# A change to a kernel

A Trainium2 kernel in Tile for eight cores. Each change is traced through the code before it is run; then its result is given, and at the end why.

## The inputs

From the reference program:

~~~python
D_MODEL = 1024
BATCH = 1
SEQ = 512
DEPTH = 2
CHUNK = 64
N_MEM = 256
SB_HEADS = 8
SB_HEAD_DIM = 64
SB_WIDTH = SB_HEADS * SB_HEAD_DIM
SB_BLOCK = 128
CV_WIDTH = D_MODEL // 2
CV_KERNEL = 31
SC_WIDTH = D_MODEL // 2
SC_KERNEL = 3
N_BRANCH = 3
OFF_SB = 0
OFF_CV = OFF_SB + 3 * SB_WIDTH
OFF_SC = OFF_CV + 2 * CV_WIDTH
OFF_GATE = OFF_SC + 3 * SC_WIDTH
IN_WIDTH = OFF_GATE + N_BRANCH * D_MODEL
XA_HEADS = 4
XA_HEAD_DIM = D_MODEL // XA_HEADS
PEER_HEADS = 8
N_KEYS = 128
N_EXPERTS = N_KEYS * N_KEYS
PEER_KEY_DIM = 128
PEER_TOPK = 16
PEER_BLOCK = 128
kernel_name = "hybrid_sb_conformer_shortconv_peer_block"
_drawn_inputs = setup_float32
def setup_float32(seed: int = 0) -> dict:
    key = jax.random.key(0)
    ks = jax.random.split(key, 24)
    f32 = jnp.float32
    nrm = lambda k, shape, s: jax.random.normal(k, shape, f32) * s
    gain = lambda k, shape: 1.0 + 0.01 * jax.random.normal(k, shape, f32)
    L, D = DEPTH, D_MODEL
    return {
        "x": jax.random.normal(ks[0], (BATCH, SEQ, D), f32),
        "mem": jax.random.normal(ks[1], (BATCH, N_MEM, D), f32),
        "norm_mix_g": gain(ks[2], (L, D)),
        "w_in": nrm(ks[3], (L, D, IN_WIDTH), D ** -0.5),
        "conv_dw_w": nrm(ks[4], (L, CV_KERNEL, CV_WIDTH), CV_KERNEL ** -0.5),
        "conv_dw_b": nrm(ks[5], (L, CV_WIDTH), 0.01),
        "conv_ln_g": gain(ks[6], (L, CV_WIDTH)),
        "conv_ln_b": nrm(ks[7], (L, CV_WIDTH), 0.01),
        "sc_w": nrm(ks[8], (L, SC_KERNEL, SC_WIDTH), SC_KERNEL ** -0.5),
        "w_branch": nrm(ks[9], (L, N_BRANCH, SB_WIDTH, D), SB_WIDTH ** -0.5),
        "b_gate": nrm(ks[10], (L, N_BRANCH * D), 0.01),
        "w_out": nrm(ks[11], (L, D, D), D ** -0.5),
        "norm_xa_g": gain(ks[12], (L, D)),
        "norm_mem_g": gain(ks[13], (L, D)),
        "xa_wq": nrm(ks[14], (L, D, D), D ** -0.5),
        "xa_wkv": nrm(ks[15], (L, D, 2 * D), D ** -0.5),
        "xa_wo": nrm(ks[16], (L, D, D), D ** -0.5),
        "norm_ffn_g": gain(ks[17], (L, D)),
        "peer_wq": nrm(ks[18], (L, D, PEER_HEADS * 2 * PEER_KEY_DIM), D ** -0.5),
        "peer_keys": nrm(ks[19], (L, PEER_HEADS, 2, N_KEYS, PEER_KEY_DIM), PEER_KEY_DIM ** -0.5),
        "peer_u": nrm(ks[20], (L, N_EXPERTS, D), D ** -0.5),
        "peer_v": nrm(ks[21], (L, N_EXPERTS, D), PEER_HEADS ** -0.5),
        "final_g": gain(ks[22], (D,)),
    }
def setup_float32(seed=0):
    import zlib
    import numpy as np
    out = dict(_drawn_inputs(seed))
    spreads = {}
    factors = {'conv_ln_g': 3.082,
     'conv_ln_b': 3.306,
     'b_gate': 3.616,
     'norm_xa_g': 5.547,
     'norm_mem_g': 4.755,
     'final_g': 31.926,
     'norm_ffn_g': 3.615}
    for name, (base, spread) in spreads.items():
        noise = np.random.default_rng([zlib.crc32(name.encode()), seed]).standard_normal(out[name].shape)
        drawn = base * np.exp(spread * noise) if base else spread * noise
        out[name] = __import__('jax').numpy.asarray(drawn.astype(out[name].dtype))
    for name, factor in factors.items():
        out[name] = (out[name] * factor).astype(out[name].dtype)
    return out
def setup_inputs():
    return {k: jnp.asarray(v).astype(jnp.bfloat16) for k, v in setup_float32(0).items()}
~~~

## The kernel

This version passes the check below. Parts that the changes do not touch are left out, as marked.

~~~python
import contextlib
import ml_dtypes
import numpy as np
from concourse import bass, mybir
from concourse.kernels.custom_comms.mesh import (
    tile_mesh_allgather_device,
    tile_mesh_alltoall_device,
    tile_mesh_reducescatter_device,
)
F32 = mybir.dt.float32
BF = mybir.dt.bfloat16
I32 = mybir.dt.int32
FH = mybir.dt.float16
ALU = mybir.AluOpType
AF = mybir.ActivationFunctionType
AX = mybir.AxisListType
RG = [list(range(8))]
T8 = ("core_a", "core_b", "hbm")
DUMP = None
def input_shard_spec():
    return {
        "x": (None, T8, None),
        "conv_dw_w": (None, None, T8),
        "conv_dw_b": (None, T8),
        "sc_w": (None, None, T8),
        "peer_u": (None, T8, None),
        "peer_v": (None, T8, None),
    }
def kernel(tc, ins, outs):
    nc = tc.nc
    V, S, G, PE, SY = nc.vector, nc.scalar, nc.gpsimd, nc.tensor, nc.sync
    es = contextlib.ExitStack()
    with es:
        sb = es.enter_context(tc.tile_pool(name="sb", bufs=1))
        pp = es.enter_context(tc.tile_pool(name="pp", bufs=1, space=bass.MemoryType.PSUM))
        def T(shape, dt, tag, bufs=None):
            return sb.tile(shape, dt, name=tag, tag=tag, bufs=bufs)
        NB = {"ps": 2, "z": 4, "tp": 2}
        def PS(shape=(128, 512), dt=F32, tag="ps", bufs=None):
            return pp.tile(list(shape), dt, name=tag, tag=tag, bufs=NB[tag])
        DEP = mybir.DependencyInfo(mybir.DependencyClass.Sync, mybir.DependencyReason.DATA)
        ORD = mybir.DependencyInfo(mybir.DependencyClass.NoSync, mybir.DependencyReason.DATA)
        flight = []
        gates = []
        def ld(out, in_, depth=3):
            i = SY.dma_start(out=out, in_=in_).ins
            if flight:
                tc.add_manual_dep(i, flight[-1].name, ORD, reason="order")
            if len(flight) >= depth:
                tc.add_manual_dep(i, flight[-depth].name, DEP, reason="pace")
            for g in gates:
                tc.add_manual_dep(i, g.name, DEP, reason="gate")
            gates.clear()
            flight.append(i)
        @contextlib.contextmanager
        def after(*insts):
            with contextlib.ExitStack() as st:
                for i in insts:
                    if i is not None:
                        st.enter_context(tc.issue_after(i.ins))
                yield
        def gate(i):
            gates.append(i.ins)
        def dump(name, ap):
            if DUMP is not None:
                d = nc.dram_tensor("dbg_" + name, list(ap.shape), ap.dtype, kind="ExternalOutput")
                nc.sync.dma_start(out=d[tuple(slice(None) for _ in ap.shape)], in_=ap)
        def bc(ap, shape):
            return ap.to_broadcast(list(shape))
        i128 = np.arange(128)
        lt = (i128[:, None] < i128[None, :]).astype(np.float32)
# ... lines 72 to 90 left out
        xin = T([64, 1024], BF, "f2", 3)
        SY.dma_start(out=xin[:, :], in_=ins["x"][0, :, :])
        cons = T([128, 1032], BF, "cons")
        S.dma_start(out=cons[:, :], in_=cst_d[:, :])
        ident, ntri, nones, mask01, mbias, onesD, onesC, ones2 = (cons[:, 128 * i:128 * i + 128] for i in range(8))
        ones2 = ones2[0:2, :]
        mixrow = T([16, 128], BF, "scb")
        SY.dma_start(out=mixrow[:, :], in_=ins["norm_mix_g"][:, :].rearrange("l (k p) -> (l k) p", p=128))
        identh = T([128, 128], FH, "identh")
        iota_i = T([128, 128], I32, "iota_i")
# ... lines 101 to 104 left out
        MAGIC = float(0x5F1FFFF9)
        RC = 0.703952253
        def add_eps(ps, which):
            PE.matmul(ps, lhsT=ones2, rhs=bc(cons[0:2, 1024 + which:1025 + which], (2, ps.shape[-1])), start=False, stop=True)
        def rsq(out, m):
            y = T([128, 64], F32, "rsy")
            t = T([128, 64], F32, "rst")
            n = out.shape[-1]
            rsq2(out, m, y[:, 0:n], t[:, 0:n])
        def rsq2(out, m, y, t):
            V.tensor_scalar(y.bitcast(I32), m.bitcast(I32), -0.5, MAGIC, ALU.mult, ALU.add)
            V.tensor_tensor(t, y, y, ALU.mult)
            V.scalar_tensor_tensor(t, t, -1.0, m, ALU.mult, ALU.mult)
            V.scalar_tensor_tensor(y, t, 2.38924456, y, ALU.add, ALU.mult)
            V.tensor_tensor(t, y, y, ALU.mult)
            V.scalar_tensor_tensor(t, t, -0.5 * RC ** 3, m, ALU.mult, ALU.mult)
            return V.scalar_tensor_tensor(out, t, 1.5 * RC, y, ALU.add, ALU.mult)
        prow = T([78, 128], BF, "cand")
        r = 0
        prow_at = {}
        for nm, rows in (("norm_xa_g", 16), ("norm_mem_g", 16), ("norm_ffn_g", 16),
                         ("conv_ln_g", 8), ("conv_ln_b", 8), ("b_gate", 6), ("final_g", 8)):
            src = ins[nm]
            if nm == "final_g":
                v = src[:].rearrange("(k p) -> k p", p=128)
# ... lines 130 to 135 left out
        crow = T([70, 64], BF, "ccode")
        G.dma_start(out=crow[0:62, :], in_=ins["conv_dw_w"][:, :, :].rearrange("l k c -> (l k) c"))
        G.dma_start(out=crow[62:68, :], in_=ins["sc_w"][:, :, :].rearrange("l k c -> (l k) c"))
        G.dma_start(out=crow[68:70, :], in_=ins["conv_dw_b"][:, :])
        pid = SY.partition_id()
        r = prow_at["b_gate"]
        for l in range(2):
            SY.dma_start(out=prow[r + 3 * l:r + 3 * l + 3, :],
                         in_=ins["b_gate"][l, :].rearrange("(n c) -> n c", c=1024)[:, bass.ds(pid * 128, 128)])
        def load_wm(l):
            wm = T([128, 8, 512], BF, "wm")
            wsrc = ins["w_in"][l, :, 0:4096].rearrange("(k p) (g c) -> k p g c", p=128, c=512)
            for k in range(8):
                ld(out=wm[:, k, :].rearrange("p (g c) -> p g c", c=64),
                             in_=wsrc[k][:, :, bass.ds(pid * 64, 64)], depth=4)
            return wm
        def load_wg(l):
            wg = T([128, 8, 384], BF, "wg")
            wsrc = ins["w_in"][l, :, 4096:7168].rearrange("(k p) c -> p k c", p=128)
            for n in (2, 1, 0):
                ld(out=wg[:, :, n * 128:n * 128 + 128], in_=wsrc[:, :, bass.ds(pid * 128 + 1024 * n, 128)])
            return wg
        def load_sq(src, tag, parts=4):
            w = T([128, 8, 1024], BF, tag)
            v = src.rearrange("(k p) c -> p k c", p=128)
            st = 8 // parts
            for i in range(parts):
                ld(out=w[:, i * st:(i + 1) * st, :], in_=v[:, i * st:(i + 1) * st, :])
            return w
        def load_rows(dram, l, g, tag):
            t = T([128, 4, 1024], BF, tag)
            v = dram[l, g * 512:(g + 1) * 512, :].rearrange("(a p) d -> p a d", p=128)
            for h in range(2):
                ld(out=t[:, 2 * h:2 * h + 2, :], in_=v[:, 2 * h:2 * h + 2, :])
            return t
        W = {}
        def load_first(l):
            W["wm", l] = load_wm(l)
            W["wg", l] = load_wg(l)
        def load_mix(l):
            wb = ins["w_branch"]
            w01 = T([128, 8, 1024], BF, "R0")
            w2 = T([128, 4, 1024], BF, "R1")
            for n in (2, 1, 0):
                dst = w2[:, :, :] if n == 2 else w01[:, n * 4:n * 4 + 4, :]
                for h in range(2):
                    ld(out=dst[:, 2 * h:2 * h + 2, :],
                       in_=wb[l, n, :, :].rearrange("(a p) d -> p a d", p=128)[:, 2 * h:2 * h + 2, :])
                if n == 1 and l == 0:
                    wkv_load()
                if n == 2 and l == 1:
                    W["wout", l] = load_sq(ins["w_out"][l, :, :], "R2")
            W["wbr", l] = (w01, w2)
            if l == 0:
                W["wout", l] = load_sq(ins["w_out"][l, :, :], "R2")
        def load_xa(l):
            W["wq", l] = load_sq(ins["xa_wq"][l, :, :], "R3")
            W["wo", l] = load_sq(ins["xa_wo"][l, :, :], "R4")
        MEM = {}
        def mem_load():
            mbuf = T([128, 4096], BF, "UT0")
            mraw = mbuf[:, 0:2048].rearrange("p (a d) -> p a d", a=2)
            ld(out=mraw, in_=ins["mem"][0, :, :].rearrange("(a p) d -> p a d", p=128))
            MEM["m"] = (mraw, mbuf[:, 2048:4096].bitcast(F32).rearrange("p (b n) -> p b n", b=4))
        mem_load()
        W["wm", 0] = load_wm(0)
# ... lines 202 to 209 left out
        def params():
            V.tensor_copy(identh[:, :], ident)
            pt = PS([128, 78], BF, "tp")
            PE.transpose(pt[:, :], prow[:, :], ident[0:78, 0:78])
            V.tensor_copy(pcol[:, :], pt[:, :])
            a0 = prow_at["conv_ln_g"]
            V.tensor_scalar(hcol[:, :], pcol[:, a0:a0 + 22], 0.5, None, ALU.mult)
        def conv_params():
            V.tensor_tensor(I2[:, :], ident[:, 0:64], ident[:, 64:128], ALU.add)
            pt = PS([128, 70], BF, "tp")
            for h in range(2):
                PE.transpose(pt[64 * h:64 * h + 64, :], crow[:, :], ident[0:70, 0:70])
            V.tensor_copy(ccol[:, :], pt[:, :])
        def gcol(nm, l):
            if nm == "norm_mix_g":
                return mixg[:, 8 * l:8 * l + 8]
            o = prow_at[nm] + 8 * l
            return pcol[:, o:o + 8]
        def build_diag(l):
            w2 = T([128, 18], F32, "w2")
# ... lines 230 to 237 left out
            V.tensor_tensor(dg[:, :, :], bc(I2[:, :].unsqueeze(1), (128, 18, 64)),
                            bc(w2[:, :].unsqueeze(2), (128, 18, 64)), ALU.mult)
            return dg
        hT = T([128, 8, 64], F32, "hT")
        px = PS([128, 8, 64], BF, "tp")
# ... lines 243 to 251 left out
            V.tensor_tensor(hg[:, :, :], hT[:, :, :], bc(gc.unsqueeze(2), (128, 8, 64)), ALU.mult)
            ms = PS([128, 64])
            for k in range(8):
                PE.matmul(ms[:, :], lhsT=onesD, rhs=sq[:, k, :], start=k == 0, stop=False)
            add_eps(ms[:, :], 0)
            mse = T([128, 64], F32, "mse", 2)
            rsq(mse[:, :], ms[:, :])
            mb = bc(mse[:, :].unsqueeze(1), (128, 8, 64))
            r2 = V.tensor_tensor(out, hg[:, :, :], mb, ALU.mult)
            if lo is not None:
                V.tensor_tensor(hg[:, :, :], hg[:, :, :], mb, ALU.mult)
                V.tensor_tensor(lo, hg[:, :, :], out, ALU.subtract)
            W["rms"] = (r1, r2)
        KVs = T([128, 2, 3, 256], FH, "KVs")
        def wkv_load():
            wkv = T([128, 2, 2, 8, 128], BF, "UV3")
            MEM["w"] = wkv
            wkv_load_l(0)
        def wkv_load_l(l):
            for b in range(2):
                ld(out=MEM["w"][:, l, b, :, :], in_=ins["xa_wkv"][l, :, 1024 * b:1024 * b + 1024]
                   .rearrange("(k p) c -> p k c", p=128)[:, :, bass.ds(pid * 128, 128)])
        def mem_prep():
            mraw, mt = MEM["m"]
            mT = T([128, 8, 256], BF, "UT2")
            mh = T([128, 2, 8, 256], BF, "UT3")
            ml = T([128, 2, 8, 256], BF, "UT1")
            msr = T([128, 4], F32, "msr")
            for a in range(2):
                S.activation(mT[:, 4 * a:4 * a + 4, :].rearrange("p a b -> p (a b)"), mraw[:, a, :], AF.Square,
                             accum_out=msr[:, a:a + 1])
            V.tensor_scalar(msr[:, 0:2], msr[:, 0:2], 1.0 / 1024, 1e-6, ALU.mult, ALU.add)
            rsq(msr[:, 2:4], msr[:, 0:2])
            for kk in range(2):
                pm = PS([128, 4, 256], BF, "tp")
                for j in range(4):
                    for a in range(2):
                        PE.transpose(pm[:, j, a * 128:(a + 1) * 128],
                                     mraw[:, a, (4 * kk + j) * 128:(4 * kk + j + 1) * 128], ident)
                V.tensor_copy(mT[:, 4 * kk:4 * kk + 4, :], pm[:, :, :])
            sq = ml[:, 0, :, :]
            S.activation(sq, mT[:, :, :], AF.Square)
            pr = PS([128, 256], F32, "tp")
            for k in range(8):
                PE.matmul(pr[:, :], lhsT=onesD, rhs=sq[:, k, :], start=k == 0, stop=False)
            add_eps(pr[:, :], 0)
            rsq2(mt[:, 0, :], pr[:, :], mt[:, 1, :], mt[:, 2, :])
            for l in range(2):
                g = gcol("norm_mem_g", l)
                for k in range(8):
                    if l == 0:
                        S.mul(mh[:, l, k, :], mT[:, k, :], g[:, k:k + 1])
                    else:
                        G.tensor_scalar(mh[:, l, k, :], mT[:, k, :], g[:, k:k + 1], None, ALU.mult)
                    if l == 0:
                        V.scalar_tensor_tensor(ml[:, l, k, :], mT[:, k, :], g[:, k:k + 1], mh[:, l, k, :],
                                               ALU.mult, ALU.subtract)
                    else:
                        G.tensor_scalar(mt[:, 3, :], mT[:, k, :], g[:, k:k + 1], None, ALU.mult)
                        G.tensor_tensor(ml[:, l, k, :], mt[:, 3, :], mh[:, l, k, :], ALU.subtract)
            MEM["p"] = (mh, ml, msr, mt)
        def mem_kv(l):
            wkv = MEM["w"]
            mh, ml, msr, mt = MEM["p"]
            pk = PS([128, 256], F32, "tp")
            for k in range(16):
                PE.matmul(pk[:, :], lhsT=wkv[:, l, 0, k % 8, :], rhs=(mh, ml)[k // 8][:, l, k % 8, :],
                          start=k == 0, stop=k == 15)
            pv = PS([128, 2, 128], F32, "tp")
            for mb in range(2):
                for k in range(16):
                    PE.matmul(pv[:, mb, :], lhsT=(mh, ml)[k // 8][:, l, k % 8, mb * 128:(mb + 1) * 128],
                              rhs=wkv[:, l, 1, k % 8, :], start=k == 0, stop=k == 15)
            tk = mt[:, 2 + l, :]
            V.tensor_tensor(tk, pk[:, :], mt[:, 0, :], ALU.mult)
            S.copy(KVs[:, l, 0, :], tk)
            V.tensor_tensor(KVs[:, l, 2, :], tk, KVs[:, l, 0, :], ALU.subtract)
            for mb in range(2):
                V.tensor_scalar(KVs[:, l, 1, mb * 128:(mb + 1) * 128], pv[:, mb, :], msr[:, 2 + mb:3 + mb], None, ALU.mult)
        SITES = ((0, 0, 3), (2, 6, 9))
        T1 = AHEAD = 13
        def mixer(l):
            wm, wg = W["wm", l], W.get(("wg", l))
            xn = T([128, 8, 64], FH, "b1", 3)
            rms(gcol("norm_mix_g", l), xn[:, :, :])
            gate(W["rms"][1])
            if l == 0:
                W["wg", 0] = load_wg(0)
                wg = W["wg", 0]
                load_mix(0)
                wkv_load_l(1)
            else:
                load_u(1)
            X = T([128, 8, 8, 64], FH, "ZA")
            tile_mesh_allgather_device(tc, X[:, :, :, :].rearrange("p s k t -> p s (k t)"),
                                       xn[:, :, :].rearrange("p k t -> p (k t)"), "R p f -> S p R f", replica_groups=RG)
            if l == 0:
                with after(*W["rms"]):
                    params()
                    mem_prep()
            MZ = T([128, 4096], FH, "ZB")
            sp = MZ[:, 0:1280]
            at = MZ[:, 1280:2560]
            qT = MZ[0:64, 2560:3072]
            kT = MZ[0:64, 3072:3584]
            vS = MZ[:, 3584:3840]
            YG = T([128, 4096], FH, "HF")
            Y12 = YG[0:64, 0:1024].rearrange("p (s n t) -> p s n t", s=8, n=2)
            Y0 = YG[0:64, 1024:1536].rearrange("p (s t) -> p s t", s=8)
            Y12r = YG[64:128, 0:1024]
            Y0r = YG[64:128, 1024:1536]
            GT = YG[:, 1536:3072].rearrange("p (n s t) -> p n s t", s=8, n=3)
            def proj(ps, w, lo, hi):
                r = None
                for k in range(8):
                    i = PE.matmul(ps, lhsT=w[:, k, lo:hi], rhs=X[:, :, k, :], start=k == 0, stop=k == 7)
                    r = r or i
                return r
            p_qk = PS()
            first = proj(p_qk[:, :], wm, 0, 128)
            with after(first):
                if l == 0:
                    conv_params()
                dg = build_diag(l)
            S.mul(qT, p_qk[0:64, :], 0.125)
            V.tensor_copy(kT, p_qk[64:128, :])
            zs = []
            for i in range(4):
                z = PS(tag="z")
                PE.matmul(z[:, 128 * i:512], lhsT=kT[:, 128 * i:128 * i + 128], rhs=qT[:, 128 * i:512],
                          start=True, stop=False, skip_group_check=True)
                zs.append(z)
            offs = [0, 512, 896, 1152]
            for i in (3, 2, 1, 0):
                n = 512 - 128 * i
                S.activation(sp[:, offs[i]:offs[i] + n], zs[i][:, 128 * i:512], AF.Softplus)
                V.tensor_tensor(sp[:, offs[i]:offs[i] + 128], sp[:, offs[i]:offs[i] + 128], mask01, ALU.mult)
            p_c = PS()
            proj(p_c[:, :], wm, 192, 320)
            th = T([64, 512], F32, "f2", 3)
            S.activation(th[:, :], p_c[64:128, :], AF.Tanh, scale=0.5)
            ub = YG[:, 3072:3614]
            V.memset(ub[0:64, 0:30], 0.0)
            V.memset(ub[64:128, 0:14], 0.0)
            V.memset(ub[64:128, 526:528], 0.0)
            V.scalar_tensor_tensor(ub[0:64, 30:542], th[:, :], 1.0, p_c[0:64, :], ALU.add, ALU.mult)
            V.tensor_copy(ub[64:128, 14:526], ub[0:64, 30:542])
            p_x = PS([64, 512])
            proj(p_x[:, :], wm, 448, 512)
            xs = T([128, 512], FH, "b1", 3)
            S.copy(xs[64:128, :], p_x[:, :])
            p_b = PS()
            proj(p_b[:, :], wm, 320, 448)
# ... lines 405 to 447 left out
                V.tensor_copy(Yc[64 * h2:64 * h2 + 64, :, 1:3, :], Yv[:, :, h2, :, :])
            uc = Yc[:, :, 1, :]
            p_m = PS([128, 64])
            for a in range(4):
                PE.matmul(p_m[:, :], lhsT=onesC, rhs=uc[:, a, :], start=a == 0, stop=a == 3)
            mean = T([128, 64], F32, "mse", 2)
            V.tensor_copy(mean[:, :], p_m[:, :])
            xc = T([128, 4, 64], F32, "f2", 3)
            V.tensor_tensor(xc[:, :, :], uc, bc(mean[:, :].unsqueeze(1), (128, 4, 64)), ALU.subtract)
            xq = T([128, 4, 64], BF, "b1", 3)
            V.tensor_tensor(xq[:, :, :], xc[:, :, :], xc[:, :, :], ALU.mult)
            p_q = PS([128, 64])
            for a in range(4):
                PE.matmul(p_q[:, :], lhsT=onesC, rhs=xq[:, a, :], start=a == 0, stop=False)
            add_eps(p_q[:, :], 1)
            rs = T([128, 64], F32, "mse", 2)
            rsq(rs[:, :], p_q[:, :])
            V.tensor_tensor(xc[:, :, :], xc[:, :, :], bc(hcol[:, 4 * l:4 * l + 4].unsqueeze(2), (128, 4, 64)), ALU.mult)
            V.tensor_tensor(xc[:, :, :], xc[:, :, :], bc(rs[:, :].unsqueeze(1), (128, 4, 64)), ALU.mult)
            V.tensor_tensor(xc[:, :, :], xc[:, :, :], bc(hcol[:, 8 + 4 * l:12 + 4 * l].unsqueeze(2), (128, 4, 64)), ALU.add)
            tt = T([128, 4, 64], F32, "f2", 3)
            S.activation(tt[:, :, :], xc[:, :, :], AF.Tanh)
            V.scalar_tensor_tensor(uc, tt[:, :, :], 1.0, xc[:, :, :], ALU.add, ALU.mult)
            if l == 1:
                KVt = load_kv(1)
            w01, w2 = W["wbr", l]
            Yw = Y0r.rearrange("p (a two t) -> p a two t", two=2, t=64)
            for h2 in range(2):
                V.tensor_copy(Yc[64 * h2:64 * h2 + 64, :, 0, :], Yw[:, :, h2, :])
            def gate_proj(j):
                p_g = PS()
                proj(p_g[:, :], wg, j * 128, j * 128 + 128)
                return S.activation(GT[:, j, :, :], p_g[:, :].rearrange("p (s t) -> p s t", t=64), AF.Tanh,
                                    bias=hcol[:, 16 + 3 * l + j:17 + 3 * l + j], scale=0.5)
            def branch(n):
                p_p = PS([128, 8, 64], tag="z")
                for d in range(8):
                    for a in range(4):
                        wsl = w01[:, n * 4 + a, d * 128:(d + 1) * 128] if n < 2 else w2[:, a, d * 128:(d + 1) * 128]
                        i = PE.matmul(p_p[:, d, :], lhsT=wsl, rhs=Yc[:, a, n, :], start=a == 0, stop=a == 3)
                return p_p, i
            def merge(n, p_p):
                mm = T([128, 512], F32, "f2", 3)
                W["m%d" % n] = V.scalar_tensor_tensor(mm[:, :], GTr[n][:, :].rearrange("p r t -> p (r t)"), 1.0,
                                       p_p[:, :, :].rearrange("p a b -> p (a b)"), ALU.add, ALU.mult)
                return mm
            def gate_xchg(n):
                tile_mesh_alltoall_device(tc, GTr[n], GT[:, n, :, :], replica_groups=RG)
            GTr = {}
            gate_proj(2)
            gate_proj(1)
            gt = gate_proj(0)
            GTf = T([128, 3, 8, 64], FH, "wg")
            GTr = [GTf[:, n, :, :] for n in range(3)]
            tile_mesh_alltoall_device(tc, GTf[:, 1:3, :, :], GT[:, 1:3, :, :], "R P n S F -> S P n R F", replica_groups=RG)
            gate_xchg(0)
            p2, _ = branch(2)
            p1, _ = branch(1)
            p0, po = branch(0)
            W["gt"], W["po"] = gt, po
            if l == 0:
                with after(gt, po):
                    mem_kv(0)
                KVt = load_kv(0)
            trans_u(l, 0, SITES[l][0], po, gt)
            m2 = merge(2, p2)
            m1 = merge(1, p1)
            V.tensor_tensor(m1[:, :], m1[:, :], m2[:, :], ALU.add)
            m0 = merge(0, p0)
            if l == 0:
                gate(W["m0"])
                load_xa(0)
                load_u(0)
            mg = T([128, 8, 64], FH, "b1", 3)
            for h in range(2):
                cs = slice(256 * h, 256 * h + 256)
                V.tensor_tensor(mg[:, 4 * h:4 * h + 4, :].rearrange("p a b -> p (a b)"), m0[:, cs], m1[:, cs], ALU.add)
            W["pe_mix", l] = dense(W["wout", l], mg, 0.5)
            dump(f"hmix{l}", hT[:, :, :])
            trans_u(l, SITES[l][0], SITES[l][1], W["pe_mix", l])
            return KVt
        def dense(w, act, scale):
            p_h = PS([128, 8, 64])
            for d in range(8):
                for k in range(8):
                    r = PE.matmul(p_h[:, d, :], lhsT=w[:, k, d * 128:(d + 1) * 128], rhs=act[:, k, :], start=k == 0, stop=k == 7)
                if d % 4 == 3:
                    hv = hT[:, d - 3:d + 1, :]
                    V.scalar_tensor_tensor(hv, p_h[:, d - 3:d + 1, :], scale, hv, ALU.mult, ALU.add)
            return r
        def load_kv(l):
            KV = T([128, 8, 2, 256], FH, "ZB")
            KL = T([128, 8, 256], FH, "wm")
            kvo = KV[:, :, :, :].rearrange("p s a b -> p s (a b)")
            with tc.collective(replica_groups=RG, shared_outs=[kvo, KL[:, :, :]], sems=2) as cc:
                cc.remote_dma_broadcast_einops(kvo, KVs[:, l, 0:2, :].rearrange("p a b -> p (a b)"), remote_sem=cc.sems[0],
                                               repeat="R p f -> S p R f")
                cc.remote_dma_broadcast_einops(KL[:, :, :], KVs[:, l, 2, :], remote_sem=cc.sems[1],
                                               repeat="R p f -> S p R f")
                cc.wait_inc(cc.sems[0], 16, acquire=[kvo])
                cc.wait_inc(cc.sems[1], 16, acquire=[KL[:, :, :]])
            return KV, KL
        def xattn(l, KVt):
            KV, KL = KVt
            hn = T([128, 8, 64], FH, "b1", 3)
            hl = T([128, 8, 64], FH, "b1", 3)
            rms(gcol("norm_xa_g", l), hn[:, :, :], hl[:, :, :])
            w = W["wq", l]
            p_q = PS([128, 8, 64])
            for hx in (hn, hl):
                for d in range(8):
                    for k in range(8):
                        PE.matmul(p_q[:, d, :], lhsT=w[:, k, d * 128:(d + 1) * 128], rhs=hx[:, k, :],
                                  start=hx is hn and d == 0 and k == 0, stop=hx is hl and k == 7, skip_group_check=True)
            q = T([128, 8, 64], FH, "b1", 3)
            for h in range(2):
                hs = slice(4 * h, 4 * h + 4)
                V.tensor_scalar(q[:, hs, :], p_q[:, hs, :], 1.0 / 16, None, ALU.mult)
            ql = T([128, 8, 64], FH, "b1", 3)
            for h in range(2):
                hs = slice(4 * h, 4 * h + 4)
                V.scalar_tensor_tensor(ql[:, hs, :], p_q[:, hs, :], 1.0 / 16, q[:, hs, :], ALU.mult, ALU.subtract)
            p_s = PS([128, 2, 256])
            for hp in range(2):
                for hh in range(2):
                    hd = 2 * hp + hh
                    for e in range(6):
                        sc_i = PE.matmul(p_s[64 * hp:64 * hp + 64, hh, :], lhsT=(q, q, ql)[e // 2][:, 2 * hd + e % 2, :],
                                  rhs=KL[:, 2 * hd + e % 2, :] if e // 2 == 1 else KV[:, 2 * hd + e % 2, 0, :],
                                  start=e == 0, stop=e == 5)
            trans_u(l, SITES[l][1], SITES[l][2], sc_i)
            nmx = T([128, 2], F32, "nmx")
            V.reduce_max(nmx[:, :], p_s[:, :, :], axis=AX.X)
            V.tensor_scalar(nmx[:, :], nmx[:, :], -1.0, None, ALU.mult)
            ssum = T([128, 2], F32, "ssum")
            ex = T([128, 2, 256], F32, "f2", 3)
            for hh in range(2):
                S.activation(ex[:, hh, :], p_s[:, hh, :], AF.Exp, bias=nmx[:, hh:hh + 1], accum_out=ssum[:, hh:hh + 1])
            V.reciprocal(ssum[:, :], ssum[:, :])
            a = T([128, 2, 256], FH, "b1", 3)
            for hh in range(2):
                V.tensor_scalar(a[:, hh, :], ex[:, hh, :], ssum[:, hh:hh + 1], None, ALU.mult)
            p_t = PS([128, 4, 128], FH)
            for hh in range(2):
                for mb in range(2):
                    PE.transpose(p_t[:, 2 * hh + mb, :], a[:, hh, mb * 128:(mb + 1) * 128], identh[:, :])
            aT = T([128, 4, 128], FH, "b1", 3)
            V.tensor_copy(aT[:, :, :], p_t[:, :, :])
            p_o = PS([128, 8, 64])
            for hd in range(4):
                hp, hh = hd // 2, hd % 2
                for cb in range(2):
                    for mb in range(2):
                        PE.matmul(p_o[:, 2 * hd + cb, :],
                                  lhsT=KV[:, 2 * hd + cb, 1, mb * 128:mb * 128 + 128],
                                  rhs=aT[:, 2 * hh + mb, 64 * hp:64 * hp + 64], start=mb == 0, stop=mb == 1)
            o = T([128, 8, 64], FH, "b1", 3)
            V.tensor_copy(o[:, :, :], p_o[:, :, :])
            W["pe_xa", l] = dense(W["wo", l], o, 1.0)
            dump(f"hxa{l}", hT[:, :, :])
        def load_u(l):
            W["u", l] = [load_rows(ins["peer_u"], l, g, f"UV{g}") for g in range(4)]
        def load_v(l):
            W["v", l] = [load_rows(ins["peer_v"], l, g, f"UV{g}") for g in range(4)]
        def load_peer(l):
            kk2 = T([128, 2, 16, 128], BF, "R1")
            kraw = kk2[:, 0, :, :]
            wp = ins["peer_wq"][l, :, :].rearrange("(k p) c -> p k c", p=128)
            res = []
            for i, tag in enumerate(("R0", "R2")):
                t = T([128, 8, 1024], BF, tag)
                for j in range(4):
                    ld(out=t[:, 2 * j:2 * j + 2, :], in_=wp[:, 2 * j:2 * j + 2, i * 1024:(i + 1) * 1024])
                res.append(t)
            W["pwq", l] = res
            ld(out=kraw, in_=ins["peer_keys"][l, :, :, :, :].rearrange("h q n c -> n (h q) c"))
            W["kraw", l] = kk2
        def trans_u(l, lo, hi, *behind):
            if lo == hi:
                return
            if lo == 0:
                W["UT", l] = [T([128, 8, 512], BF, f"UT{g}") for g in range(4)]
            UT = W["UT", l]
            with after(*behind):
                for e in range(lo, hi):
                    raw = W["u", l][e // 4]
                    for h in range(2):
                        p_t = PS([128, 4, 128], BF, "tp")
                        for k in range(4):
                            PE.transpose(p_t[:, k, :], raw[:, e % 4, (4 * h + k) * 128:(4 * h + k + 1) * 128], ident)
                        S.copy(UT[e // 4][:, 4 * h:4 * h + 4, (e % 4) * 128:(e % 4 + 1) * 128], p_t[:, :, :])
        def trans_k(l):
            with after(W["pe_xa", l]):
                trans_k_(l)
        def trans_k_(l):
            kT = W["kraw", l][:, 1, :, :]
            for hb in range(2):
                p_t = PS([128, 8, 128], BF, "tp")
                for j in range(8):
                    PE.transpose(p_t[:, j, :], W["kraw", l][:, 0, 8 * hb + j, :], ident)
                S.copy(kT[:, 8 * hb:8 * hb + 8, :], p_t[:, :, :])
            W["kT", l] = kT
        SEGS = ((0, 1, 16, 0), (1, 2, 8, 16), (3, 2, 4, 32), (5, 11, 2, 40))
        NC_ = 62
        def peer(l):
            hn = T([128, 8, 64], FH, "b1", 3)
            rms(gcol("norm_ffn_g", l), hn[:, :, :])
            gate(W["rms"][1])
            load_v(l)
            if l == 0:
                load_xa(1)
            HF = T([128, 8, 8, 64], FH, "HF")
            tile_mesh_allgather_device(tc, HF[:, :, :, :].rearrange("p s k t -> p s (k t)"),
                                       hn[:, :, :].rearrange("p k t -> p (k t)"), "R p f -> S p R f", replica_groups=RG)
            PT = T([128, 4096], FH, "wm")
            q = PT[:, 0:1024].rearrange("p (a t) -> p a t", t=64)
            key = PT[:, 1024:3072].bitcast(F32).rearrange("p (a n) -> p a n", n=128)
            kreg = PT[:, 1024:3072].bitcast(F32)
            sreg = PT[:, 3072:4096].bitcast(F32)
            for b in range(2):
                p_q = PS([128, 8, 64])
                for d in range(8):
                    for k in range(8):
                        PE.matmul(p_q[:, d, :], lhsT=W["pwq", l][b][:, k, d * 128:(d + 1) * 128], rhs=hn[:, k, :],
# ... lines 672 to 700 left out
            for i0, ni, nj, off in SEGS:
                def o(t):
                    return t[:, :, off:off + ni * nj].rearrange("p a (i j) -> p a i j", j=nj)
                def s1(t):
                    return bc(t[:, :, 0, i0:i0 + ni].unsqueeze(3), (128, 4, ni, nj))
                def s2(t):
                    return bc(t[:, :, 1, 0:nj].unsqueeze(2), (128, 4, ni, nj))
                V.tensor_tensor(o(cand), s1(va), s2(va), ALU.add)
                V.tensor_tensor(o(cc), s1(code), s2(code), ALU.bitwise_or)
# ... lines 710 to 738 left out
            dump(f"gb{l}", gb[:, :, :])
            trans_u(l, SITES[l][2], T1, W["pe_xa", l])
            UT = W["UT", l]
            Z = [T([128, 8, 512], FH, "ZA"), T([128, 8, 512], FH, "ZB")]
            def u_tile(e):
                if e + AHEAD < 16 and e + AHEAD >= T1:
                    trans_u(l, e + AHEAD, e + AHEAD + 1)
                p_a = PS(tag="z")
                for k in range(8):
                    PE.matmul(p_a[:, :], lhsT=UT[e // 4][:, k, (e % 4) * 128:(e % 4 + 1) * 128], rhs=HF[:, :, k, :],
                              start=k == 0, stop=k == 7)
                S.activation(Z[e // 8][:, e % 8, :], p_a[:, :], AF.Gelu)
# ... lines 751 to 754 left out
            OH = [T([128, 2, 128, 16], FH, "UT0"), T([128, 2, 128, 16], FH, "UT1")]
            GS = T([128, 4, 2048], FH, "R2")
            GR = T([128, 4, 2048], FH, "R0")
# ... lines 758 to 760 left out
                for j in range(2):
                    V.tensor_tensor(oh[:, j, :, :], iotaE[:, :, :], bc(gb[:, 1 + j, tsl].unsqueeze(1), (128, 128, 16)),
                                    ALU.is_equal)
                V.tensor_tensor(oh[:, 0, :, :], oh[:, 0, :, :], bc(gb[:, 0, tsl].unsqueeze(1), (128, 128, 16)), ALU.mult)
                gsv = GS[:, q4, :].rearrange("p (e t) -> p e t", t=16)
                for t4 in range(4):
                    p_g = PS([128, 4, 128])
                    for j in range(4):
                        t = t4 * 4 + j
                        PE.matmul(p_g[:, j, :], lhsT=oh[:, 1, :, t], rhs=oh[:, 0, :, t], start=True, stop=True)
                    dst = gsv[:, :, t4 * 4:t4 * 4 + 4]
                    src = p_g[:, :, :].rearrange("p t e -> p e t")
                    S.copy(dst, src)
                tile_mesh_alltoall_device(tc, GR[:, q4, :].rearrange("p (s f) -> p s f", s=8),
                                          GS[:, q4, :].rearrange("p (s f) -> p s f", s=8), replica_groups=RG)
                for e in range(8 + 2 * q4, 10 + 2 * q4):
                    u_tile(e)
            for ec in range(2):
                for q4 in range(4):
                    grv = GR[:, q4, :].rearrange("p (s e t) -> p e s t", s=8, t=16)
                    zv = Z[ec][:, :, :].rearrange("p e (s t) -> p e s t", t=64)[:, :, :, 16 * q4:16 * q4 + 16]
                    zm = V.tensor_tensor(zv, zv, grv[:, ec * 8:ec * 8 + 8, :, :], ALU.mult)
            if l == 0:
                load_mix(1)
            YS = T([128, 2, 2048], FH, "UT2")
            yr = T([128, 2, 256], FH, "scb")
            Vt = W["v", l]
            for hf in range(2):
                for db in range(4):
                    p_y = PS([128, 2, 256], tag="ps" if hf and db < 2 else "z")
                    for j in range(2):
                        d = 2 * db + j
                        for e in range(16):
                            zv = Z[e // 8][:, e % 8, :].rearrange("p (s t) -> p s t", t=64)[:, :, 32 * hf:32 * hf + 32]
                            PE.matmul(p_y[:, j, :], lhsT=Vt[e // 4][:, e % 4, d * 128:(d + 1) * 128], rhs=zv,
                                      start=e == 0, stop=e == 15)
                    if hf == 0:
                        dst = YS[:, 0, :].rearrange("p (s d t) -> p s d t", s=8, t=32)[:, :, 2 * db:2 * db + 2, :]
                    else:
                        dst = YS[:, 1, 1024 * (db // 2):1024 * (db // 2) + 1024].rearrange(
                            "p (s d t) -> p s d t", s=8, t=32)[:, :, 2 * (db % 2):2 * (db % 2) + 2, :]
                    src = p_y[:, :, :].rearrange("p d (s t) -> p s d t", t=32)
                    if db % 2:
                        V.tensor_copy(dst, src)
                    else:
                        S.copy(dst, src)
                    if hf == 0 and db < 3 or db % 2 == 0:
                        continue
                    d0, d1 = (0, 8) if hf == 0 else (2 * db - 2, 2 * db + 2)
                    n = 32 * (d1 - d0)
                    tile_mesh_reducescatter_device(
                        tc, yr[:, hf, 32 * d0:32 * d1],
                        YS[:, hf, :].rearrange("p (s f) -> p s f", s=8)[:, :, 32 * d0:32 * d1] if hf == 0 else
                        YS[:, hf, 1024 * (db // 2):1024 * (db // 2) + 1024].rearrange("p (s f) -> p s f", s=8),
                        "R p S f -> S p f", replica_groups=RG)
                    hv = hT[:, d0:d1, 32 * hf:32 * hf + 32]
                    V.tensor_tensor(hv, hv, yr[:, hf, 32 * d0:32 * d1].rearrange("p (d t) -> p d t", t=32), ALU.add)
            dump(f"hffn{l}", hT[:, :, :])
        for l in range(2):
            KVt = mixer(l)
            load_peer(l)
            if l == 0:
                with after(W["pe_mix", 0]):
                    mem_kv(1)
            xattn(l, KVt)
            trans_k(l)
            peer(l)
        fn = T([128, 8, 64], BF, "b1", 3)
        o = prow_at["final_g"]
        rms(pcol[:, o:o + 8], fn[:, :, :])
        p_f = PS([128, 4, 128], BF, "tp")
        for k in range(8):
            PE.transpose(p_f[64 * (k // 4):64 * (k // 4) + 64, k % 4, :], fn[:, k, :], ident)
        fs = T([128, 512], BF, "b1", 3)
        V.tensor_copy(fs[:, :], p_f[:, :, :].rearrange("p a b -> p (a b)"))
        FA = T([128, 2, 8, 256], BF, "HF")
        with tc.collective(replica_groups=RG, shared_outs=[FA[:, 0, :, :], FA[:, 1, :, :]], sems=2) as cc:
            for c in range(2):
                cc.remote_dma_broadcast_einops(FA[:, c, :, :], fs[:, 256 * c:256 * c + 256], remote_sem=cc.sems[c],
                                               repeat="R p f -> S p R f")
            for c in range(2):
                cc.wait_inc(cc.sems[c], 16, acquire=[FA[:, c, :, :]])
        for c in range(2):
            for hh in range(2):
                (SY, S)[hh].dma_start(
                    out=outs[0][0, :, hh * 512 + c * 256:hh * 512 + c * 256 + 256].rearrange("(s t) d -> t s d", t=64),
                    in_=FA[64 * hh:64 * hh + 64, c, :, :])
~~~

## The check

Each version is built for the chip and then run in the instruction-level simulator with its race detector on. The run must end, and the outputs must be finite and agree with the reference within bounds. A version can fail by a data race, a semaphore race, a deadlock, NaN or inf, wrong values, a read of memory that it has not written, or a refusal by the build. The simulator fills memory that was never written with NaN and refuses most reads of bytes that still belong to an earlier tile. Tile gives a tile its slot at its first write; tiles of one tag take their slots in the order in which the code first writes them, while other ready work may be reordered; a deadlock over slots is found when the kernel is built.

## Change 1, to the kernel above

~~~diff
--- before.py
+++ after.py
@@ -311,6 +311,8 @@
                         G.tensor_tensor(ml[:, l, k, :], mt[:, 3, :], mh[:, l, k, :], ALU.subtract)
             MEM["p"] = (mh, ml, msr, mt)
         def mem_kv(l):
+            mem_evac(l, mem_mm(l))
+        def mem_mm(l):
             wkv = MEM["w"]
             mh, ml, msr, mt = MEM["p"]
             pk = PS([128, 256], F32, "tp")
@@ -322,6 +324,10 @@
                 for k in range(16):
                     PE.matmul(pv[:, mb, :], lhsT=(mh, ml)[k // 8][:, l, k % 8, mb * 128:(mb + 1) * 128],
                               rhs=wkv[:, l, 1, k % 8, :], start=k == 0, stop=k == 15)
+            return pk, pv
+        def mem_evac(l, kvp):
+            pk, pv = kvp
+            mh, ml, msr, mt = MEM["p"]
             tk = mt[:, 2 + l, :]
             V.tensor_tensor(tk, pk[:, :], mt[:, 0, :], ALU.mult)
             S.copy(KVs[:, l, 0, :], tk)
@@ -339,7 +345,7 @@
                 W["wg", 0] = load_wg(0)
                 wg = W["wg", 0]
                 load_mix(0)
-                wkv_load_l(1)
+                W["wq", 0] = load_sq(ins["xa_wq"][0, :, :], "R3")
             else:
                 load_u(1)
             X = T([128, 8, 8, 64], FH, "ZA")
@@ -507,8 +513,7 @@
             W["gt"], W["po"] = gt, po
             if l == 0:
                 with after(gt, po):
-                    mem_kv(0)
-                KVt = load_kv(0)
+                    kvp = mem_mm(0)
             trans_u(l, 0, SITES[l][0], po, gt)
             m2 = merge(2, p2)
             m1 = merge(1, p1)
@@ -516,12 +521,16 @@
             m0 = merge(0, p0)
             if l == 0:
                 gate(W["m0"])
-                load_xa(0)
+                W["wo", 0] = load_sq(ins["xa_wo"][0, :, :], "R4")
                 load_u(0)
+                wkv_load_l(1)
             mg = T([128, 8, 64], FH, "b1", 3)
             for h in range(2):
                 cs = slice(256 * h, 256 * h + 256)
                 V.tensor_tensor(mg[:, 4 * h:4 * h + 4, :].rearrange("p a b -> p (a b)"), m0[:, cs], m1[:, cs], ALU.add)
+            if l == 0:
+                mem_evac(0, kvp)
+                KVt = load_kv(0)
             W["pe_mix", l] = dense(W["wout", l], mg, 0.5)
             dump(f"hmix{l}", hT[:, :, :])
             trans_u(l, SITES[l][0], SITES[l][1], W["pe_mix", l])
~~~

### Trace

1. The diff, in order.
 - `mem_kv(l)` becomes `mem_evac(l, mem_mm(l))`. `mem_mm` holds the matmuls into `pk`, `pv` (PSUM tag `tp`, 2 slots) and reads `MEM["w"]` and `mh`/`ml`.
 - `mem_mm` returns `pk, pv`. `mem_evac` unpacks them, takes `MEM["p"]` again, and writes `mt[:, 2 + l, :]` and `KVs`.
 - In `mixer(0)`, after `load_mix(0)`, `wkv_load_l(1)` is replaced by the load of `W["wq", 0]` into tag `R3`.
 - `mem_kv(0)` and `load_kv(0)` after the branches become `kvp = mem_mm(0)` alone.
 - After `gate(W["m0"])`, `load_xa(0)` becomes the `R4` load of `wo`. `load_u(0)` stays (tags `UV0` to `UV3`), and `wkv_load_l(1)` now follows it.
 - `mem_evac(0, kvp)` and `load_kv(0)` stand after the `mg` additions and before `dense`.

2. The split of `mem_kv`. Does each half still have its names? `mem_mm` unpacks `mh, ml, msr, mt` and `wkv`. `mem_evac` unpacks `pk, pv` and the same `MEM["p"]`, so `tk`, `msr` and `mt` are defined. `mem_kv(1)` in the main loop still runs both halves in sequence. `pk` is [128, 256] F32 = 1 KiB and `pv` is [128, 2, 128] F32 = 1 KiB, one bank each. All operands are those of the old single function, on the same engines. This closes.

3. `tp` slots held longer. For l = 0, `pk` and `pv` occupy both `tp` slots from `mem_mm(0)` until `mem_evac(0, kvp)`. Is another `tp` tile first written in between, and does the evacuation depend on it? The call between is `trans_u(l, 0, SITES[l][0], po, gt)` with `SITES[0] = (0, 0, 3)`, so lo = hi = 0 and it returns at `if lo == hi`. `merge` uses `f2`, and `mg` uses `b1`. `dense` uses `ps` and comes later. The second `trans_u(0, 0, 0)` also returns. The first later `tp` users are `mem_kv(1)` and `trans_u(0, 0, 3)` in `xattn`, both after the evacuation. No slot cycle arises here.

4. `KVt` and the exchange. `KVt = load_kv(0)` now sits before `return KVt`, so the name is set for l = 0; for l = 1 it is set earlier, as before. `load_kv` sends `KVs[:, 0, ...]`, which `mem_evac(0, kvp)` writes just above in code order. Its destinations take tag `ZB` (previous holder `MZ`) and tag `wm` (previous holder the layer-0 `wm`). Both were last read in the mixer's attention and projections, ahead of this point. The exchange closes on that.

5. `wq` and `wo`. The `R3` tile is first written by the `load_sq` in the first hunk of `mixer`; for l = 0 this is its only load, since `load_xa(0)` is gone. `W["wq", 0]` and `W["wo", 0]` both exist before `xattn(0, KVt)` reads them. `load_xa(1)` in `peer(0)` takes the next `R3` and `R4` tiles. Names and shapes hold.

6. The moved `wkv_load_l(1)`: which bytes does it write? `wkv_load()` makes `wkv = T([128, 2, 2, 8, 128], BF, "UV3")` and stores it in `MEM["w"]`. That is 2·2·8·128 = 4096 elements, 8 KiB per partition. `load_rows` makes `T([128, 4, 1024], BF, tag)`, also 8 KiB, and `load_u` calls it with `f"UV{g}" for g in range(4)`. So g = 3 uses tag `UV3` as well. `T` passes `bufs=None`, so the pool's `bufs=1` applies: one slot. `wkv` got it at the first DMA of `wkv_load_l(0)`, inside `load_mix(0)` at n = 1.

7. When does `UV3` become free? The release of `wkv` depends on all accessors of that tile. These are the two DMAs of `wkv_load_l(0)`, the 48 matmuls of `mem_mm(0)`, the two DMAs of `wkv_load_l(1)`, and the 48 matmuls of `mem_kv(1)`, which reads `wkv[:, 1, ...]`. In the version before the change, `load_u(0)` also met an occupied `UV3`, but its DMAs only had to outwait `mem_kv(1)`, whose weights had been fetched far earlier in the chain. What remains ahead of `mem_kv(1)` now?

8. The load chain by hand. In `load_u(0)` the `ld` calls are U0a, U0b, U1a, U1b, U2a, U2b, U3a, U3b (two per row group); then `wkv_load_l(1)` gives Wb0 and Wb1. Each `ld` runs `tc.add_manual_dep(i, flight[-1].name, ORD, reason="order")`.
 - U0a (first): ordered after the last `wo` DMA, and it needs `UV0`; nothing here ties it to `wkv`.
 - U2b (middle): ordered after U2a and paced on U1a, three entries back in `flight`.
 - U3a: ordered after U2b, and it is the first write of the new `UV3` tile, so it needs the slot that `wkv` holds.
 - U3b: ordered after U3a.
 - Wb0: `flight[-1]` is U3b, giving an order edge; `flight[-3]` is U2b, giving the pace wait.
 - Wb1 (last): `flight[-1]` is Wb0; `flight[-3]` is U3a, with the `DEP` class, a real wait on U3a's completion.

9. Could the order edge be harmless because it is `NoSync`? It carries no semaphore, but it still puts U3b before Wb0 in the schedule. Wb1 is stronger: its `DEP` on U3a is a full synchronised dependency. So U3a needs the release of `wkv`; the release needs Wb1 (and the matmuls that read Wb0's and Wb1's bytes); Wb1 needs U3a. The loop closes without engine timing entering, and no reordering of other ready work breaks it.

10. Could the old tile be abandoned before Wb0, making this a stale-tile access rather than a cycle? `MEM["w"]` still names the same tile object, and the code never makes a second `wkv`. The release is derived from all its accessors, later ones in code included. The prior code relied on that too: `mem_kv(1)` reads `wkv` after `load_u(0)` in program order. So the slot is held, not stolen.

11. The remaining places. `mt` lives in tag `UT0`, and `mem_evac(0)` and `mem_kv(1)` read it before `trans_u(0, 0, 3)` first writes the new `UT` tiles. The loads after Wb1, from those of `load_peer(0)` on, queue behind the stuck ones and add nothing new. `build_diag` and `rms` are partly left out, but neither takes a `UV` tag in the lines shown, and the finding does not rest on them.

12. Weighing. One fault was found, and it is certain on every schedule: the `UV3` slot wait of `load_u(0)` and the ordered, paced `wkv_load_l(1)` behind it wait on each other. The scheduler meets it while allocating slots, before anything runs. Everything else the change touches holds. The forecast is a deadlock over the `UV3` slot, found when the kernel is built.

Verdict before the run: it deadlocks (chance of passing: 2 in 100).

### Result

The version deadlocked.

~~~text
concourse.bass_interp.DeadlockException: Deadlock detected!
Tile HF_2404 (needed by I-2452, InstMemset from kernel.py::400) is waiting for a slot of tag 'HF' (without tag= or offset=, a tile's tag is its name) of pool 'sb' (bufs=1); all of that tag's slots are held by HF_1335.
Tile UV3_777 (needed by I-778, InstDMACopy from kernel.py::46) is waiting for a slot of tag 'UV3' (without tag= or offset=, a tile's tag is its name) of pool 'sb' (bufs=1); all of that tag's slots are held by UV3_194.
If the tiles on a line above must be live at the same time, raise bufs= for their tag or give some of them another tag.
Core 0, ins I-779, InstDMACopy from kernel.py::46 deadlocked waiting for instruction I-778, InstDMACopy from kernel.py::46 to start in instruction I-779
Core 0, ins I-780, InstDMACopy from kernel.py::46 deadlocked waiting for instruction I-779, InstDMACopy from kernel.py::46 to start in instruction I-780
Core 0, ins I-869, InstDMACopy from kernel.py::46 deadlocked waiting for instruction I-868, InstDMACopy from kernels/tile_own_213c8247
~~~

## Trying a fix

Step 8 found it: I-778, needing UV3_777 while UV3_194 holds the slot, is U3a. I-779 and I-780, queued behind, fit U3b and Wb0. The HF line is downstream; the last line is cut. Repair: issue both l=1 `wkv` DMAs before `load_u(0)`, keeping the later fetch.

~~~diff
--- before.py
+++ after.py
@@ -523,6 +523,6 @@
                 gate(W["m0"])
                 W["wo", 0] = load_sq(ins["xa_wo"][0, :, :], "R4")
+                wkv_load_l(1)
                 load_u(0)
-                wkv_load_l(1)
             mg = T([128, 8, 64], FH, "b1", 3)
             for h in range(2):
~~~

The `wkv` DMAs now wait only on `wo` loads, so `mem_kv(1)` can read them and release `UV3`; U3a then takes the slot. No tile is added, and the layer-1 half is disjoint from the bytes that `mem_mm(0)` reads. The remaining risk is a second fault hidden by the deadlock, such as in the later `load_kv(0)` exchange, but its buffers and `KVs` halves appear properly ordered. A pass is likely. Chance of passing: 88 in 100.

The patched version passed the check.

The pass confirms that the two layer-1 `wkv` loads can run ahead of `load_u(0)` and that no second fault lay behind the deadlock; the patched version was not run on a chip. The patch cures the fault by turning edges round: the order and pace edges of `ld` now run from the two `wkv` loads to the first row loads. It gives up only the place of the `peer_u` rows ahead of those two loads. The split of `mem_kv`, the early `wq` load and the later exchange stay.

## Why change 1 failed

A slot passes to a new tile only after every access of the old one, those later in the code included. So no access of the old tile may be ordered behind the new tile's first write. The rule comes from Tile's slot handling; the order and pace edges in `ld` are what broke it here. The change put both layer-1 `wkv` loads behind U3a, and U3a waits for the slot of the tile that they write. Before the change, `wkv_load_l(1)` stood right after `load_mix(0)`, ahead of `load_u(0)`, so the row loads into `UV3` waited for `mem_kv(1)` and nothing in `mem_kv(1)` waited for them.

On a chip. The build stops while the instructions are being ordered, so no program exists and nothing reaches a chip.

The trace in hindsight. The forecast was right, by the right cause. Steps 6 to 9 decided it, and they hold. The result settles the doubt in step 10: the old tile held its slot. The `HF` line was not foreseen; the patched version, which changes nothing about that tag, passes, so that line was a consequence. The pass also bears out steps 2 to 5, which cleared the split, the `tp` slots, the exchange and the `wq` and `wo` loads. Step 11 mentions the left-out lines only to set them aside.

To carry over. When any access of a tile is moved behind the first write of a newer tile that needs its slot, check whether an edge, or a chain of edges, orders that access after the write.
